# A change to a kernel

A Trainium2 kernel in Tile for eight cores. Each change is traced through the code before it is run; then its result is given, and at the end why.

## The inputs

From the reference program:

~~~python
D_MODEL = 1024
BATCH = 1
SEQ = 256
DEPTH = 2
N_Q_HEADS = 8
N_KV_HEADS = 2
HEAD_DIM = 128
Q_GROUP = N_Q_HEADS // N_KV_HEADS
ATTN_WIDTH = N_Q_HEADS * HEAD_DIM
KV_WIDTH = N_KV_HEADS * HEAD_DIM
ROPE_AXIS_DIM = HEAD_DIM // 2
ROPE_THETA = 10000.0
GRID_W = 64
Q_BLOCK = 128
LRU_WIDTH = D_MODEL
LRU_BLOCKS = 8
LRU_BLOCK_W = LRU_WIDTH // LRU_BLOCKS
CONV_WIDTH = 4
CONV_PAD_LEFT = 2
CONV_PAD_RIGHT = 1
LRU_C = 8.0
N_BRANCHES = 2
IN_WIDTH = ATTN_WIDTH + 2 * KV_WIDTH + 2 * LRU_WIDTH + N_BRANCHES * D_MODEL
D_FF = 2816
N_EXPERTS = 8
TOP_K = 2
EXPERT_FF = 3584
N_DENSE = (DEPTH + 1) // 2
N_MOE = DEPTH // 2
N_MOD = 6
NORM_EPS = 1e-6
kernel_name = "hybrid_rglru_gqa_axialrope_moe_encoder"
~~~

The reference program's inputs, by name, type and shape, before any split over the cores:

~~~text
x: bfloat16 [1, 256, 1024]
c: bfloat16 [1, 1024]
w_mod: bfloat16 [2, 1024, 6144]
b_mod: bfloat16 [2, 6144]
w_in: bfloat16 [2, 1024, 5632]
q_norm_gain: bfloat16 [2, 128]
k_norm_gain: bfloat16 [2, 128]
conv_w: bfloat16 [2, 4, 1024]
conv_b: bfloat16 [2, 1024]
lru_w_a: bfloat16 [2, 2, 8, 128, 128]
lru_b_a: bfloat16 [2, 2, 1024]
lru_w_x: bfloat16 [2, 2, 8, 128, 128]
lru_b_x: bfloat16 [2, 2, 1024]
lru_lambda: bfloat16 [2, 2, 1024]
w_o_attn: bfloat16 [2, 1024, 1024]
w_o_lru: bfloat16 [2, 1024, 1024]
w_out: bfloat16 [2, 1024, 1024]
ffn_w_gate: bfloat16 [1, 1024, 2816]
ffn_w_up: bfloat16 [1, 1024, 2816]
ffn_w_down: bfloat16 [1, 2816, 1024]
router_w: bfloat16 [1, 1024, 8]
router_b: bfloat16 [1, 8]
moe_w_gate: bfloat16 [1, 8, 1024, 3584]
moe_w_up: bfloat16 [1, 8, 1024, 3584]
moe_w_down: bfloat16 [1, 8, 3584, 1024]
final_gain: bfloat16 [1024]
~~~

## The kernel

This version passes the check below. Parts that the changes do not touch are left out, as marked.

~~~python
import math
from contextlib import ExitStack, contextmanager
import numpy as np
import ml_dtypes
import concourse.tile as tile
import concourse.bass as bass
from concourse import mybir
ALL = ("core_a", "core_b", "hbm")
BF = mybir.dt.bfloat16
F32 = mybir.dt.float32
ACT = mybir.ActivationFunctionType
OP = mybir.AluOpType
GROUPS = [list(range(8))]
EPS = 1e-6
P = 128
S = 256
def input_shard_spec():
    return {
        "w_mod": (None, None, ALL),
        "conv_w": (None, None, ALL),
        "conv_b": (None, ALL),
        "lru_w_a": (None, None, ALL, None, None),
        "lru_w_x": (None, None, ALL, None, None),
        "lru_b_a": (None, None, ALL),
        "lru_b_x": (None, None, ALL),
        "lru_lambda": (None, None, ALL),
        "w_o_attn": (None, None, ALL),
        "w_o_lru": (None, None, ALL),
        "w_out": (None, None, ALL),
        "ffn_w_gate": (None, None, ALL),
        "ffn_w_up": (None, None, ALL),
        "ffn_w_down": (None, ALL, None),
        "moe_w_gate": (None, ("core_a",), None, ("core_b", "hbm")),
        "moe_w_up": (None, ("core_a",), None, ("core_b", "hbm")),
        "moe_w_down": (None, ("core_a",), ("core_b", "hbm"), None),
    }
def _consts():
    f = np.arange(32)
    inv = np.exp(-math.log(10000.0) * (2.0 * f / 64)).astype(np.float32)
    t = np.arange(256)
    ang = np.stack([(t // 64)[:, None] * inv, (t % 64)[:, None] * inv], axis=1)
    cos = np.stack([np.cos(ang)] * 2, axis=2).reshape(256, 128)
    sin = np.stack([-np.sin(ang), np.sin(ang)], axis=2).reshape(256, 128)
    cos = cos.reshape(2, 128, 128).transpose(1, 0, 2).reshape(128, 256)
    sin = sin.reshape(2, 128, 128).transpose(1, 0, 2).reshape(128, 256)
    ident = np.eye(128)
    ones = np.ones((128, 128))
    sel = np.zeros((128, 2, 32))
    for p in range(128):
        for tt in range(2):
            sel[p, tt, (p % 16) * 2 + tt] = 1.0
    before = np.triu(np.ones((128, 128)), 1)
    cb = np.concatenate([ident, ones, sel.reshape(128, 64), before], axis=1).astype(ml_dtypes.bfloat16)
    iota8 = np.arange(8)
    rowc = np.arange(256) + 1
    cf = np.concatenate([ident, np.tile(iota8, (128, 1)), np.full((128, 2), -0.5), np.tile(rowc, (128, 1))], axis=1).astype(np.float32)
    cs = np.concatenate([cos, sin], axis=1).astype(np.float32)
    return cb, cf, cs
def kernel(tc, ins, outs):
    nc = tc.nc
    out = outs[0]
    V, A, G, T, SY = nc.vector, nc.scalar, nc.gpsimd, nc.tensor, nc.sync
    cb_np, cf_np, cs_np = _consts()
    cbd = nc.inline_tensor(cb_np, name="cb_const")
    cfd = nc.inline_tensor(cf_np, name="cf_const")
    csd = nc.inline_tensor(cs_np, name="cs_const")
    pid = nc.partition_id()
    with ExitStack() as es:
        es.enter_context(nc.allow_low_precision("bf16 operands"))
# ... lines 70 to 77 stand in the diff
                T.matmul(jp[:], ident, a, start=True, stop=True)
        bulk = []
        LAG = 4
        def load(o, i, paced=True):
            d = SY.dma_start(out=o, in_=i)
            if paced and len(bulk) >= LAG:
                tc.add_manual_dep(d.ins, bulk[-LAG].ins.name,
                                  mybir.DependencyInfo(mybir.DependencyClass.Sync, mybir.DependencyReason.DATA), reason="pace")
            bulk.append(d)
        open_ = []
        @contextmanager
        def exchange(outs):
            with tc.collective(replica_groups=GROUPS, shared_outs=outs, sems=len(outs)) as cc:
                open_.append((cc, iter(cc.sems)))
                yield
                open_.pop()
        def send(dst, src, **pattern):
            cc, it = open_[-1]
            sem = next(it)
            inc = cc.remote_dma_broadcast_einops(dst, src, remote_sem=sem, **pattern)
            cc.wait_inc(sem, inc, acquire=[dst])
        def all_gather(dst, src):
            send(dst, src, repeat="R p f -> S p R f")
        cb = pa.tile([P, 448], BF, name="cb")
        cf = pa.tile([P, 394], F32, name="cf")
        ident, ones = cb[:, 0:128], cb[:, 128:256]
        sel = cb[:, 256:320].rearrange("p (t m) -> p t m", t=2)
        before = cb[:, 320:448]
        identf, iota8, iotaS = cf[:, 0:128], cf[:, 128:136], cf[:, 138:394]
        mh_t = pa.tile([P, 2], F32, name="mhalf")
        G.memset(mh_t[:], -0.5)
        mhalf = mh_t[:]
        onesf = pa.tile([P, P], F32, name="onesf")
        G.memset(onesf[:], 1.0)
        modT = [pa.tile([P, 8, 6], F32, name=f"modT{l}") for l in range(2)]
        x3k = pa.tile([P, 8, S], BF, name="x3k")
        rwhl = pa.tile([P, 2, 8, 8], BF, name="rwhl")
        lcst = pa.tile([P, 8], F32, name="lcst")
        sc2p = pa.tile([P, 8], F32, name="sc2p")
        giota = pa.tile([P, 4], F32, name="giota")
        Wg, Wu, Wd = {}, {}, {}
        def moe_tile(pool, e, w):
            d, n = ((Wg, "Wg"), (Wu, "Wu"), (Wd, "Wd"))[w]
            d[e] = pool.tile([P, 7, 1024] if w == 2 else [P, 8, 896], BF, name=f"{n}{e}")
        def moe_load(e, w):
            t = (Wg, Wu, Wd)[w][e]
            src = ins[("moe_w_gate", "moe_w_up", "moe_w_down")[w]][0, e]
            for a in range(0, 8 if w < 2 else 7):
                load(t[:, a], src[a * 128:(a + 1) * 128])
        for e, w in ((0, 0), (0, 1), (0, 2), (1, 0)):
            moe_tile(pa, e, w)
        pw_cm = tc.sbuf_pool(name="pw", bufs=1, side="right")
        pw = pw_cm.__enter__()
        pl_cm = tc.sbuf_pool(name="pl0", bufs=1, side="left")
        pl0 = pl_cm.__enter__()
        pm_cm = tc.sbuf_pool(name="pmod", bufs=1, side="right")
        pmod = pm_cm.__enter__()
        share = {"h0": "T0", "h1": "T1"}
        def tmp(shape, dt, name, bufs=1):
            name = share.get(name, name)
            return pw.tile(shape, dt, name=name, tag=name, bufs=bufs)
# ... lines 139 to 142 left out
        SY.dma_start(out=rb[0][:], in_=ins["c"].rearrange("o (k p) -> (o k) p", p=P))
        A.dma_start(out=cb[:], in_=cbd[:, :])
        for a in range(0, 8, 4):
            load(wmod[0][:, a:a + 4, :], ins["w_mod"][0, a * 128:(a + 4) * 128].rearrange("(k p) f -> p k f", p=P), False)
        A.dma_start(out=rb[8][:], in_=ins["b_mod"].rearrange("l (k p) -> (l k) p", p=P))
        A.dma_start(out=xtok[:], in_=ins["x"][0].rearrange("(t p) f -> p t f", p=P))
# ... lines 149 to 154 left out
        def load_wo(l, w):
            for i, n in enumerate(["w_o_attn", "w_o_lru", "w_out"]):
# ... lines 157 to 159 left out
        def load_lru(l):
# ... lines 161 to 163 left out
            lruw.append(w)
# ... lines 165 to 175 left out
        for o_, i_ in ((cs[:], csd[:, :]),
                       (grow[:, 0], ins["q_norm_gain"].rearrange("(o l) d -> o l d", o=1).broadcast_to([P, 2, 128])),
                       (grow[:, 1], ins["k_norm_gain"].rearrange("(o l) d -> o l d", o=1).broadcast_to([P, 2, 128])),
# ... lines 179 to 183 left out
            SY.dma_start(out=o_, in_=i_)
        SY.dma_start(out=cf[:], in_=cfd[:, :])
# ... lines 186 to 190 left out
        SY.dma_start(out=rwt[:], in_=ins["router_w"][0].rearrange("(k p) e -> p k e", p=P))
        SY.dma_start(out=rbt[:], in_=ins["router_b"].broadcast_to([P, 8]))
# ... lines 193 to 201 left out
        def vec_rows(a, b):
            pr = ps([P, 104], BF)
            T.transpose(pr[:, 0:b - a], rb[a][:], ident[0:b - a, 0:b - a])
# ... lines 205 to 207 left out
        A.activation(out=cth[:], in_=vecs[:, 0:8], func=ACT.Tanh, scale=0.5)
        cact2 = pw.tile([P, 8], F32, name="cact2")
        V.scalar_tensor_tensor(out=cact2[:], in0=cth[:], scalar=1.0, in1=vecs[:, 0:8], op0=OP.add, op1=OP.mult)
        cact = pw.tile([P, 8, 2], BF, name="cact")
        V.tensor_scalar(out=cact[:, :, 0], in0=cact2[:], scalar1=0.5, scalar2=None, op0=OP.mult)
        V.scalar_tensor_tensor(out=cact[:, :, 1], in0=cact2[:], scalar=0.5, in1=cact[:, :, 0], op0=OP.mult, op1=OP.subtract)
        vec_rows(8, 104)
        sc, shbf, gown = [], [], []
        def do_mod(l):
            pm = ps([P, 6, 2])
# ... lines 218 to 221 left out
            V.reduce_sum(out=mine[:], in_=pm[:], axis=mybir.AxisListType.X)
            raw = raws[l]
            all_gather(raw[:], mine[:])
            m = modT[l]
            mf = m[:].rearrange("p a b -> p (a b)")
            V.tensor_tensor(out=mf, in0=raw[:].rearrange("p a b -> p (a b)"), in1=vecs[:, 8 + 48 * l:8 + 48 * (l + 1)], op=OP.add)
            s_ = pw.tile([P, 2, 8], F32, name=f"sc_{l}")
            for i, ty in enumerate((1, 4)):
                V.tensor_scalar(out=s_[:, i, :], in0=mf[:, ty * 8:ty * 8 + 8], scalar1=1.0, scalar2=None, op0=OP.add)
            sc.append(s_)
            b_ = pw.tile([P, 2, 8], BF, name=f"shb_{l}")
            for i, ty in enumerate((0, 3)):
                V.tensor_copy(out=b_[:, i, :], in_=mf[:, ty * 8:ty * 8 + 8])
            shbf.append(b_)
# ... lines 236 to 238 left out
            for i, ty in enumerate((2, 5)):
                V.tensor_scalar(out=gh[:, i:i + 1], in0=go[:, ty:ty + 1], scalar1=0.5, scalar2=None, op0=OP.mult)
            gown.append(gh)
        raws = [pw.tile([P, 8, 6], F32, name=f"modraw{l}") for l in range(2)]
        with exchange([raws[0][:]]):
# ... lines 244 to 246 left out
        for t in range(2):
            A.activation(out=jnk[:, t], in_=xtok[:, t], func=ACT.Square, accum_out=ss0[:, t:t + 1])
        V.tensor_scalar(out=ss0[:], in0=ss0[:], scalar1=1.0 / 1024, scalar2=EPS, op0=OP.mult, op1=OP.add)
        rs0 = pw.tile([P, 2], F32, name="rs0")
        G.tensor_tensor(out=rs0[:], in0=ss0[:], in1=mhalf, op=OP.pow)
        dg0 = pw.tile([P, 2, 128], F32, name="nm_d", tag="nm_d")
        for t in range(2):
            V.tensor_scalar(out=dg0[:, t], in0=ident, scalar1=rs0[:, t:t + 1], scalar2=None, op0=OP.mult)
        prw = ps([P, S])
        T.matmul(prw[:], onesf[:], dg0[:].rearrange("p t f -> p (t f)"), start=True, stop=True)
        rsb0 = pw.tile([P, S], F32, name="nm_rsb", tag="nm_rsb")
        A.activation(out=rsb0[:], in_=prw[:], func=ACT.Copy)
        xnT = pw.tile([P, 8, S], F32, name="agol", tag="agol")
        for kk in range(4):
            pt = ps([P, 2, S], BF)
            for i in range(2):
                for t in range(2):
                    k = 2 * kk + i
                    T.transpose(pt[:, i, t * 128:(t + 1) * 128], xtok[:, t, k * 128:(k + 1) * 128], ident)
            V.tensor_tensor(out=xnT[:, 2 * kk:2 * kk + 2, :], in0=pt[:], in1=rsb0[:].rearrange("p (o s) -> p o s", o=1).broadcast_to([P, 2, S]), op=OP.mult)
# ... lines 267 to 270 left out
        def diags(l):
            for j in range(4):
                V.tensor_scalar(out=diag[:, l, j], in0=ident, scalar1=vec2[:, 4 * l + j:4 * l + j + 1], scalar2=None, op0=OP.mult)
# ... lines 274 to 282 left out
        class Fold:
            def __init__(f, x, l, which):
# ... lines 285 to 287 left out
                for kk in range(3):
                    A.activation(out=f.sq[:, 2 * kk:2 * kk + 2], in_=x[:, 2 * kk:2 * kk + 2, :], func=ACT.Square)
# ... lines 290 to 297 left out
            def stats(f):
                pcol = ps([P, 2])
# ... lines 300 to 303 left out
                V.tensor_scalar(out=f.m[:], in0=pcol[:], scalar1=1.0 / 1024, scalar2=EPS, op0=OP.mult, op1=OP.add)
                f.rcol = tmp([P, 2], F32, "nm_r", 2)
                G.tensor_tensor(out=f.rcol[:], in0=f.m[:], in1=mhalf, op=OP.pow)
                f.em = tmp([P, 2], F32, "nm_e", 2)
                V.tensor_scalar(out=f.em[:], in0=f.m[:], scalar1=EPS, scalar2=None, op0=OP.mult)
                f.dg = tmp([P, 2, 128], F32, "nm_d")
                f.inv = tmp([P, 2], F32, "nm_i", 2)
                for t in range(2):
                    V.tensor_scalar(out=f.dg[:, t], in0=identf, scalar1=f.rcol[:, t:t + 1], scalar2=None, op0=OP.mult)
                V.tensor_tensor(out=f.inv[:], in0=f.m[:], in1=f.rcol[:], op=OP.mult)
            def rows(f):
                prow = ps([P, S])
                T.matmul(prow[:], onesf[:], f.dg[:].rearrange("p t f -> p (t f)"), start=True, stop=True)
                f.rsb = tmp([P, S], F32, "nm_rsb")
                A.activation(out=f.rsb[:], in_=prow[:], func=ACT.Copy)
                pin = ps([1, S])
                for t in range(2):
                    T.matmul(pin[:, t * 128:(t + 1) * 128], f.inv[:, t:t + 1], identf, start=True, stop=True)
                f.irow = tmp([1, S], BF, "nm_ir")
                A.activation(out=f.irow[:], in_=pin[:], func=ACT.Copy)
        def bias_row(l, which, w, n, name):
            r = pw.tile([1, n], BF, name=name)
            for a in range(0, n, 448):
                b = min(n, a + 448)
                p_ = ps([1, 448])
                for k in range(8):
                    T.matmul(p_[:, 0:b - a], shbf[l][:, which, k:k + 1], w(k)[:, a:b], start=(k == 0), stop=(k == 7))
                V.tensor_copy(out=r[:, a:b], in_=p_[:, 0:b - a])
            return r
        def update(psum, g, nx):
            src, dst = xown[cur[0]], xown[1 - cur[0]]
            xb = tmp([P, S], BF, "xb")
            V.scalar_tensor_tensor(out=xb[:], in0=psum[:], scalar=g, in1=src[:], op0=OP.mult, op1=OP.add)
            V.scalar_tensor_tensor(out=dst[:], in0=psum[:], scalar=g, in1=src[:], op0=OP.mult, op1=OP.add)
            cur[0] = 1 - cur[0]
            all_gather(nx[:], xb[:])
            warm(xb[:], 14)
            return nx
        def mixer(l, f, h, hlo, win, wo, brow, middle=None):
            agol = pw.tile([P, 2, 8, S], BF, name="agol", tag="agol")
            ag_m = pw.tile([P, 8, S], BF, name="sq", tag="sq")
            nx = x3k if l == 1 else pw.tile([P, 8, S], BF, name="xT", tag="xT", bufs=2)
# ... lines 346 to 348 left out
            with exchange(outs_):
                return mixer_(l, f, h, hlo, win, wo, brow, middle, agol, ag_m, nx)
        def mixer_(l, f, h, hlo, win, wo, brow, middle, agol, ag_m, nx):
            def proj(i, close=True):
                p_ = ps([P, S])
                for k in range(8):
                    T.matmul(p_[:], win[:, k, i, :], h[:, k, :], start=(k == 0), stop=(f is None and k == 7))
                if close:
                    bias(p_, i)
                return p_
            def bias(p_, i):
                if f is not None:
                    T.matmul(p_[:], brow[:, i * 128:(i + 1) * 128], f.irow[:], start=False, stop=True)
# ... lines 362 to 367 left out
            for t in range(2):
                p_ = ps([P, 3, 128])
# ... lines 370 to 375 left out
            bias(pxr, 0)
            for t in range(2):
                p_ = pq[t]
                if f is not None:
                    T.matmul(p_[:].rearrange("p a f -> p (a f)"), f.irow[:, t * 128:(t + 1) * 128], brow[:, 128:512], start=False, stop=False)
                for k in range(8):
                    T.matmul(p_[:, 0:2].rearrange("p a f -> p (a f)"), hlo[:, k, t * 128:(t + 1) * 128],
                             win[:, k, 1:3, :].rearrange("p a f -> p (a f)"), start=False, stop=(k == 7))
            xrp = tmp([P, 260], BF, "xrp")
            G.memset(xrp[:, 0:2], 0.0)
            G.memset(xrp[:, 258:260], 0.0)
# ... lines 387 to 390 left out
            pc = ps([P, S])
            for j in range(4):
                T.matmul(pc[:], diag[:, l, j], xrp[:, j:j + 256], start=(j == 0), stop=(j == 3))
            xc = tmp([P, S], BF, "xc")
            V.tensor_scalar(out=xc[:], in0=pc[:], scalar1=vec2[:, 8 + l:9 + l], scalar2=None, op0=OP.add)
            vt = tmp([P, 2, 128], BF, "vt")
            qkr = tmp([P, 2, 2, 128], F32, "qkr")
            for t in range(2):
                s2 = tmp([P, 2], F32, "s2", 2)
                jk = tmp([P, 128], BF, "jk", 2)
                for i in range(2):
                    A.activation(out=jk[:], in_=pq[t][:, i], func=ACT.Square, accum_out=s2[:, i:i + 1])
                V.tensor_scalar(out=s2[:], in0=s2[:], scalar1=1.0 / 128, scalar2=EPS if f is None else f.em[:, t:t + 1], op0=OP.mult, op1=OP.add)
                r2 = tmp([P, 2], F32, "r2", 2)
                G.tensor_tensor(out=r2[:], in0=s2[:], in1=mhalf, op=OP.pow)
                t1 = tmp([P, 2, 128], F32, "t1_q", 2)
                V.tensor_tensor(out=t1[:], in0=pq[t][:, 0:2], in1=gcos[:, l, t], op=OP.mult)
# ... lines 408 to 411 left out
                V.tensor_tensor(out=t1[:], in0=t1[:], in1=t2[:], op=OP.add)
                for i in range(2):
                    V.tensor_scalar(out=qkr[:, t, i], in0=t1[:, i], scalar1=r2[:, i:i + 1], scalar2=None, op0=OP.mult)
                A.activation(out=vt[:, t], in_=pq[t][:, 2], func=ACT.Copy, scale=1.0 if f is None else f.rcol[:, t:t + 1])
            thr = tmp([P, 2, S], F32, "thr")
            thi = tmp([P, 2, S], F32, "thi")
            for d in range(2):
                for g_, o_, q_ in ((0, thr, 2 * l + d), (2, thi, 4 + 2 * l + d)):
                    p_ = ps([P, S])
                    T.matmul(p_[:], lruw[l][:, g_ + d, :], xc[:], start=True, stop=True)
                    A.activation(out=o_[:, d], in_=p_[:], func=ACT.Tanh, scale=0.5, bias=hb[:, q_:q_ + 1])
            pgs = [proj(4), proj(5)]
            qkT = tmp([P, 2, S], F32, "qkT")
            pqk = ps([P, 2, S])
            for t in range(2):
                for i in range(2):
                    T.transpose(pqk[:, i, t * 128:(t + 1) * 128], qkr[:, t, i], identf)
            V.tensor_copy(out=qkT[:], in_=pqk[:])
            pt = tmp([P, 2, S], BF, "pT")
            ptp = ps([P, 2, S], BF)
            psc = ps([P, 2, S])
            for t in range(2):
                T.matmul(psc[:, t], qkT[:, 0, t * 128:(t + 1) * 128], qkT[:, 1], start=True, stop=True)
            pgs.append(proj(6))
            mx = tmp([P, 2], F32, "mx", 2)
            V.reduce_max(out=mx[:], in_=psc[:], axis=mybir.AxisListType.X)
# ... lines 438 to 440 left out
            for t in range(2):
                ex = A.activation(out=pe[:, t], in_=psc[:, t], func=ACT.Exp, scale=128 ** -0.5, bias=mx[:, t:t + 1], accum_out=sm[:, t:t + 1])
            V.reciprocal(out=sm[:], in_=sm[:])
            pn = tmp([P, 2, S], BF, "pn")
            for t in range(2):
                V.tensor_scalar(out=pn[:, t], in0=pe[:, t], scalar1=sm[:, t:t + 1], scalar2=None, op0=OP.mult)
                for c in range(2):
                    T.transpose(ptp[:, c, t * 128:(t + 1) * 128], pn[:, t, c * 128:(c + 1) * 128], ident)
            V.tensor_copy(out=pt[:], in_=ptp[:])
            po = ps([P, S])
            for c in range(2):
                T.matmul(po[:], vt[:, c], pt[:, c], start=(c == 0), stop=(c == 1))
            ot = tmp([P, S], BF, "ot")
            A.activation(out=ot[:], in_=po[:], func=ACT.Copy)
            ag_o, ag_l = agol[:, 0], agol[:, 1]
            all_gather(ag_o, ot[:])
# ... lines 457 to 459 left out
            for d in range(2):
                q_ = 2 * l + d
                A.activation(out=a_[:, d], in_=thr[:, d], func=ACT.Exp, scale=c4n[:, q_:q_ + 1], bias=c4n[:, q_:q_ + 1])
                A.activation(out=Tt[:, d], in_=thr[:, d], func=ACT.Tanh, scale=c2[:, q_:q_ + 1], bias=c2b[:, q_:q_ + 1])
                V.scalar_tensor_tensor(out=thi[:, d], in0=thi[:, d], scalar=1.0, in1=xc[:], op0=OP.add, op1=OP.mult)
                V.scalar_tensor_tensor(out=thi[:, d], in0=a_[:, d], scalar=1.0, in1=thi[:, d], op0=OP.add, op1=OP.mult)
            xg = tmp([P, S], F32, "xg")
            if f is None:
                A.activation(out=xg[:], in_=pgs[0][:], func=ACT.Copy)
# ... lines 469 to 471 left out
            A.activation(out=g2[:], in_=xg[:], func=ACT.Square, scale=math.sqrt(0.044715))
            V.scalar_tensor_tensor(out=g2[:], in0=g2[:], scalar=1.0, in1=xg[:], op0=OP.add, op1=OP.mult)
            gth = tmp([P, S], F32, "gth")
            last_tanh = []
            lt = A.activation(out=gth[:], in_=g2[:], func=ACT.Tanh, scale=math.sqrt(2.0 / math.pi))
            V.scalar_tensor_tensor(out=gth[:], in0=gth[:], scalar=1.0, in1=xg[:], op0=OP.add, op1=OP.mult)
            last_tanh.append(lt)
            gts = []
            for i in range(2):
                pg_ = pgs[1 + i]
                t_ = tmp([P, S], F32, f"gt{i}")
                if f is None:
                    lt = A.activation(out=t_[:], in_=pg_[:], func=ACT.Tanh, scale=0.5)
                else:
                    V.tensor_tensor(out=t_[:], in0=pg_[:], in1=f.rsb[:], op=OP.mult)
                    lt = A.activation(out=t_[:], in_=t_[:], func=ACT.Tanh, scale=0.5)
                gts.append(t_)
                last_tanh.append(lt)
            sq_ = A.activation(out=thr[:], in_=Tt[:], func=ACT.Sqrt)
            for o_ in last_tanh + [ex]:
                tc.add_manual_dep(sq_.ins, o_.ins.name, mybir.DependencyInfo(mybir.DependencyClass.NoSync, mybir.DependencyReason.DATA), reason="table order")
            hs = []
            for d in range(2):
                V.tensor_tensor(out=thi[:, d], in0=thr[:, d], in1=thi[:, d], op=OP.mult)
                h_ = Tt[:, d]
                if d == 0:
                    V.tensor_tensor_scan(out=h_, data0=a_[:, d], data1=thi[:, d], initial=0.0, op0=OP.mult, op1=OP.add)
                else:
                    V.tensor_tensor_scan(out=h_[:, ::-1], data0=a_[:, d, ::-1], data1=thi[:, d, ::-1], initial=0.0, op0=OP.mult, op1=OP.add)
                hs.append(h_)
            V.tensor_tensor(out=hs[0], in0=hs[0], in1=hs[1], op=OP.add)
            yl = tmp([P, S], BF, "yl")
            V.scalar_tensor_tensor(out=yl[:], in0=hs[0], scalar=0.25, in1=gth[:], op0=OP.mult, op1=OP.mult)
            all_gather(ag_l, yl[:])
            for i, ag in enumerate((ag_o, ag_l)):
                py = ps([P, S])
                for k in range(8):
                    T.matmul(py[:], wo[:, i, k, :], ag[:, k, :], start=(k == 0), stop=(k == 7))
                V.scalar_tensor_tensor(out=gts[i][:], in0=gts[i][:], scalar=1.0, in1=py[:], op0=OP.add, op1=OP.mult)
# ... lines 511 to 513 left out
            V.tensor_tensor(out=mg[:], in0=gts[0][:], in1=gts[1][:], op=OP.add)
            all_gather(ag_m[:], mg[:])
            warm(mg[:], 14)
            pm = ps([P, S])
# ... lines 518 to 520 left out
        def middle0():
# ... lines 522 to 525 left out
            pto = ps([P, S], BF)
            for t in range(2):
                T.transpose(pto[:, t * 128:(t + 1) * 128], xot[:, t], ident)
# ... lines 529 to 534 left out
        V.tensor_copy(out=xw[:], in_=xnT[:, 7])
        warm(xw[:], 12)
        h0lo = pw.tile([P, 8, S], BF, name="hlo", tag="hlo")
        m0f = modT[0][:].rearrange("p a b -> p (a b)")
        nsh = pw.tile([P, 8], F32, name="nsh")
        V.tensor_scalar(out=nsh[:], in0=m0f[:, 0:8], scalar1=-1.0, scalar2=None, op0=OP.mult)
        for k in range(8):
            h_last = V.tensor_scalar(out=h0[:, k], in0=xnT[:, k], scalar1=sc[0][:, 0, k:k + 1], scalar2=m0f[:, k:k + 1], op0=OP.mult, op1=OP.add)
        with tc.issue_after(h_last.ins):
            pr2 = ps([P, 22], BF)
            T.transpose(pr2[:], rows2[0:22, :], ident[0:22, 0:22])
# ... lines 546 to 551 left out
            A.activation(out=sp_e[:], in_=sp_a[:], func=ACT.Exp)
            sp_l = pw.tile([P, 4], F32, name="sp_l")
            A.activation(out=sp_l[:], in_=sp_e[:], func=ACT.Ln, bias=1.0)
# ... lines 555 to 558 left out
            V.tensor_tensor(out=c4[:], in0=sp_m[:], in1=sp_l[:], op=OP.add)
# ... lines 560 to 568 left out
        for k in range(8):
            hm = tmp([P, S], F32, "t1_q", 2)
            A.activation(out=hm[:], in_=h0[:, k], func=ACT.Identity, bias=nsh[:, k:k + 1])
# ... lines 572 to 575 left out
        pm_cm.__exit__(None, None, None)
        pb_cm = tc.sbuf_pool(name="pb", bufs=1, side="right", reuse_waits="tile")
        pb = pb_cm.__enter__()
# ... lines 579 to 584 left out
        m1f = modT[1][:].rearrange("p a b -> p (a b)")
        V.tensor_scalar(out=sc2p[:], in0=m1f[:, 32:40], scalar1=1.0, scalar2=None, op0=OP.add)
        rwf = pw.tile([P, 8, 8], F32, name="rwf")
        V.tensor_tensor(out=rwf[:], in0=rwt[:], in1=sc2p[:].rearrange("p (k o) -> p k o", o=1).broadcast_to([P, 8, 8]), op=OP.mult)
        V.tensor_copy(out=rwhl[:, 0], in_=rwf[:])
        V.tensor_tensor(out=rwhl[:, 1], in0=rwf[:], in1=rwhl[:, 0], op=OP.subtract)
        V.tensor_tensor(out=rwf[:], in0=rwt[:], in1=m1f[:, 24:32].rearrange("p (k o) -> p k o", o=1).broadcast_to([P, 8, 8]), op=OP.mult)
        rss = pw.tile([P, 8], F32, name="rss")
        V.reduce_sum(out=rss[:], in_=rwf[:].rearrange("p k e -> p e k"), axis=mybir.AxisListType.X)
        plc = ps([P, 8])
        T.matmul(plc[:], onesf[:], rss[:], start=True, stop=True)
        V.tensor_tensor(out=lcst[:], in0=plc[:], in1=rbt[:], op=OP.add)
        f = Fold(x1, 0, 1)
        rcv = pw.tile([P, 8, S], BF, name="hlo", tag="hlo")
        x2 = pw.tile([P, 8, S], BF, name="xT", tag="xT", bufs=2)
        ffx = exchange([rcv[:], x2[:]])
        ffx.__enter__()
        hid = pw.tile([P, 3, S], BF, name="fhid")
        gu = []
        def ffn_in(j, br=False):
            w_ = 128 if j < 2 else 96
            for p_, wt, b_ in zip(gu[j], (wfg, wfu), (bfg, bfu)):
                if br:
                    T.matmul(p_[0:w_, :], b_[:, j * 128:j * 128 + w_], f.irow[:], start=False, stop=True)
                else:
                    for k in range(8):
                        T.matmul(p_[0:w_, :], wt[:, k, j * 128:j * 128 + w_], f.h[:, k, :], start=(k == 0), stop=False)
        for j in range(2):
            gu.append([ps([P, S]), ps([P, S])])
            ffn_in(j)
            if j == 0:
                f.stats()
        f.rows()
        for j in range(3):
            w_ = 128 if j < 2 else 96
            if j == 2:
                gu.append([ps([P, S]), ps([P, S])])
                ffn_in(2)
            ffn_in(j, True)
            pg, pu = gu[j]
            g_ = tmp([P, S], F32, "t1_q", 2)
            V.tensor_tensor(out=g_[0:w_], in0=pg[0:w_], in1=f.rsb[0:w_], op=OP.mult)
            th = tmp([P, S], F32, f"gt{j % 2}")
            A.activation(out=th[0:w_], in_=g_[0:w_], func=ACT.Tanh, scale=0.5)
            u_ = tmp([P, S], F32, "t2_q", 2)
            V.tensor_tensor(out=u_[0:w_], in0=pu[0:w_], in1=f.rsb[0:w_], op=OP.mult)
            V.tensor_tensor(out=u_[0:w_], in0=u_[0:w_], in1=g_[0:w_], op=OP.mult)
            V.scalar_tensor_tensor(out=hid[0:w_, j, :], in0=th[0:w_], scalar=1.0, in1=u_[0:w_], op0=OP.add, op1=OP.mult)
        part = pw.tile([P, 8, S], BF, name="hT", tag="hT")
        for o in range(4):
            pd = ps([P, 2, S])
            for i in range(2):
                for j in range(3):
                    w_ = 128 if j < 2 else 96
                    T.matmul(pd[:, i], wfd[0:w_, j, (2 * o + i) * 128:(2 * o + i + 1) * 128], hid[0:w_, j, :], start=(j == 0), stop=(j == 2))
            if o % 2 == 0:
                V.tensor_copy(out=part[:, 2 * o:2 * o + 2, :], in_=pd[:])
            else:
                A.activation(out=part[:, 2 * o:2 * o + 2, :], in_=pd[:], func=ACT.Copy)
        send(rcv[:], part[:], rearrange="R p S f -> S p R f")
        brow = bias_row(1, 0, lambda k: win1[:, k].rearrange("p a f -> p (a f)"), 896, "brow")
        psum = ps([P, S])
        for r in range(8):
            T.matmul(psum[:], ident, rcv[:, r, :], start=(r == 0), stop=(r == 7))
        update(psum, gown[0][:, 1:2], x2)
        ffx.__exit__(None, None, None)
        pl_cm.__exit__(None, None, None)
        pm1 = es.enter_context(tc.sbuf_pool(name="pm1", bufs=1, side="left", reuse_waits="tile"))
        for w in (1, 2):
            moe_tile(pm1, 1, w)
            moe_load(1, w)
        f = Fold(x2, 1, 0)
        mixer(1, f, f.h, None, win1, wo1, brow)
        pb_cm.__exit__(None, None, None)
        pw_cm.__exit__(None, None, None)
# ... lines 660 to 665 stand in the diff
            return pc_.tile(shape, dt, name=name, tag=name, bufs=bufs)
        for e in (2, 3):
# ... lines 668 to 675 stand in the diff
            for i in range(2):
# ... lines 677 to 693 stand in the diff
        for t in range(2):
# ... lines 695 to 701 stand in the diff
        for i in range(2):
            V.tensor_tensor(out=hit[:, i], in0=giota[:].rearrange("p (o e) -> p o e", o=1).broadcast_to([P, 2, 4]),
# ... lines 704 to 725 stand in the diff
        A.activation(out=dth[:], in_=df[:], func=ACT.Tanh, scale=0.5)
        cw = ct([P, 2, 4], F32, "cw")
        V.tensor_tensor(out=cw[:], in0=hit[:, 0], in1=hit[:, 1], op=OP.subtract)
# ... lines 729 to 862 stand in the diff
~~~

## The check

Each version is built for the chip and then run in the instruction-level simulator with its race detector on. The run must end, and the outputs must be finite and agree with the reference within bounds. A version can fail by a data race, a semaphore race, a deadlock, NaN or inf, wrong values, a read of memory that it has not written, or a refusal by the build. The simulator fills memory that was never written with NaN and refuses most reads of bytes that still belong to an earlier tile. Tile gives a tile its slot at its first write; tiles of one tag take their slots in the order in which the code first writes them, while other ready work may be reordered; a deadlock over slots is found when the kernel is built.

## Change 1, to the kernel above

~~~diff
--- before.py
+++ after.py
@@ -70,8 +70,13 @@
         pa = es.enter_context(tc.sbuf_pool(name="pa", bufs=1, side="left"))
         pp_cm = tc.psum_pool(name="pp", bufs=7)
         ppool = [pp_cm.__enter__()]
+        turn = [0, False]
         def ps(shape, dt=F32):
-            return ppool[0].tile(shape, dt, name="ps", tag="ps")
+            tag = "ps"
+            if turn[1]:
+                turn[0] += 1
+                tag = ("ps", "psb")[turn[0] % 2]
+            return ppool[0].tile(shape, dt, name="ps", tag=tag)
         def warm(a, n):
             jp = ppool[0].tile([P, 256], F32, name="warm", tag="warm", bufs=1)
             for _ in range(n):
@@ -660,6 +665,7 @@
         pp_cm.__exit__(None, None, None)
         pp = es.enter_context(tc.psum_pool(name="pp2", bufs=4, reuse_waits="tile"))
         ppool[0] = pp
+        turn[1] = True
         pc_cm = tc.sbuf_pool(name="pc", bufs=1, side="left", reuse_waits="tile")
         pc_ = pc_cm.__enter__()
         def ct(shape, dt, name, bufs=1):
@@ -668,8 +674,11 @@
             for w in range(3):
                 moe_tile(pc_, e, w)
                 moe_load(e, w)
-        xo = pa.tile([P, 8, 32], BF, name="xo")
+        xo = ct([P, 8, 32], BF, "xo")
         V.tensor_copy(out=xo[:], in_=x3k[:, :, bass.ds(pid * 32, 32)])
+        yr = ct([P, 2, 1024], BF, "yr")
+        tail = exchange([yr[:]])
+        tail.__enter__()
         xp = x3k[:].rearrange("p k (q t) -> p k t q", t=2)
         pl = ps([P, 2, 8])
         for t in range(2):
@@ -677,17 +686,23 @@
                 for k in range(8):
                     T.matmul(pl[:, t], xp[:, k, t], rwhl[:, i, k], start=(i == 0 and k == 0), stop=(i == 1 and k == 7))
         ss = ct([P, 2], F32, "ss")
-        ptk = []
         xtk = ct([P, 2, 1024], BF, "xtk")
-        for t in range(2):
-            p_ = ps([P, 1024], BF)
-            for k in range(8):
-                T.transpose(p_[:, k * 128:(k + 1) * 128], xp[:, k, t], ident)
-            A.activation(out=xtk[:, t], in_=p_[:], func=ACT.Square, accum_out=ss[:, t:t + 1])
-            ptk.append(p_)
-        V.tensor_scalar(out=ss[:], in0=ss[:], scalar1=1.0 / 1024, scalar2=EPS, op0=OP.mult, op1=OP.add)
         rs = ct([P, 2], F32, "rs")
-        G.tensor_tensor(out=rs[:], in0=ss[:], in1=mhalf, op=OP.pow)
+        def token_major(dst, stats):
+            pts = []
+            for t in range(2):
+                p_ = ps([P, 1024], BF)
+                for k in range(8):
+                    T.transpose(p_[:, k * 128:(k + 1) * 128], xp[:, k, t], ident)
+                if stats:
+                    A.activation(out=dst[:, t], in_=p_[:], func=ACT.Square, accum_out=ss[:, t:t + 1])
+                pts.append(p_)
+            if stats:
+                V.tensor_scalar(out=ss[:], in0=ss[:], scalar1=1.0 / 1024, scalar2=EPS, op0=OP.mult, op1=OP.add)
+                G.tensor_tensor(out=rs[:], in0=ss[:], in1=mhalf, op=OP.pow)
+            A.activation(out=dst[:, 0], in_=pts[0][:], func=ACT.Copy, scale=rs[:, 0:1])
+            return lambda: V.tensor_scalar(out=dst[:, 1], in0=pts[1][:], scalar1=rs[:, 1:2], scalar2=None, op0=OP.mult)
+        second = token_major(xtk, True)
         lg = ct([P, 2, 8], F32, "lg")
         m8 = ct([P, 2, 8], F32, "m8")
         ix = ct([P, 2, 8], mybir.dt.uint32, "ix")
@@ -695,7 +710,6 @@
             V.scalar_tensor_tensor(out=lg[:, t], in0=pl[:, t], scalar=rs[:, t:t + 1], in1=lcst[:], op0=OP.mult, op1=OP.add)
             V.max(out=m8[:, t], in_=lg[:, t])
             V.max_index(out=ix[:, t], in_max=m8[:, t], in_values=lg[:, t])
-            A.activation(out=xtk[:, t], in_=ptk[t][:], func=ACT.Copy, scale=rs[:, t:t + 1])
         ixf = ct([P, 2, 2], F32, "ixf")
         V.tensor_copy(out=ixf[:], in_=ix[:, :, 0:2])
         hit = ct([P, 2, 2, 4], BF, "hit")
@@ -704,22 +718,37 @@
                             in1=ixf[:, :, i:i + 1].broadcast_to([P, 2, 4]), op=OP.is_equal)
         M = ct([P, 2, 4], BF, "M")
         V.tensor_tensor(out=M[:], in0=hit[:, 0], in1=hit[:, 1], op=OP.add)
+        second()
         pcm = ps([P, 3, 4])
         T.matmul(pcm[:, 0], before, M[:, 0], start=True, stop=True)
         T.matmul(pcm[:, 1], ones, M[:, 0], start=True, stop=False)
         T.matmul(pcm[:, 1], before, M[:, 1], start=False, stop=True)
         T.matmul(pcm[:, 2], ones, M[:, 0], start=True, stop=False)
         T.matmul(pcm[:, 2], ones, M[:, 1], start=False, stop=True)
-        il = ct([1, 4], mybir.dt.int32, "il")
-        V.tensor_copy(out=il[:], in_=pcm[0:1, 2])
         s1 = ct([P, 2, 4], F32, "s1")
         V.scalar_tensor_tensor(out=s1[:], in0=pcm[:, 0:2], scalar=1.0, in1=M[:], op0=OP.add, op1=OP.mult)
-        def b64(a):
-            return a.rearrange("p t (e o) -> p t e o", o=1).broadcast_to([P, 2, 4, 64])
-        oh = ct([P, 2, 4, 64], BF, "oh")
-        for t in range(2):
-            V.tensor_tensor(out=oh[:, t:t + 1], in0=iotaS[:, 0:64].rearrange("p (o e s) -> p o e s", o=1, e=1).broadcast_to([P, 1, 4, 64]),
-                            in1=s1[:, t:t + 1].rearrange("p t (e o) -> p t e o", o=1).broadcast_to([P, 1, 4, 64]), op=OP.is_equal)
+        def bW(a, w):
+            return a.rearrange("p t (e o) -> p t e o", o=1).broadcast_to([P, a.shape[1], 4, w])
+        def one_hot(dst, w, first):
+            for t in range(2):
+                V.tensor_tensor(out=dst[:, t:t + 1], in0=iotaS[:, first:first + w].rearrange("p (o e s) -> p o e s", o=1, e=1).broadcast_to([P, 1, 4, w]),
+                                in1=bW(s1[:, t:t + 1], w), op=OP.is_equal)
+        oh = ct([P, 2, 4, 128], BF, "oh")
+        one_hot(oh, 128, 0)
+        WID = (64, 96, 112, 128, 160, 256)
+        nmx = ct([1, 1], F32, "nmx")
+        V.reduce_max(out=nmx[:], in_=pcm[0:1, 2], axis=mybir.AxisListType.X)
+        il = ct([1, 1], mybir.dt.int32, "il")
+        idf = ct([1, 1], F32, "idf")
+        V.tensor_scalar(out=idf[:], in0=nmx[:], scalar1=float(WID[0]), scalar2=None, op0=OP.is_gt)
+        for w in WID[1:-1]:
+            V.scalar_tensor_tensor(out=idf[:], in0=nmx[:], scalar=float(w), in1=idf[:], op0=OP.is_gt, op1=OP.add)
+        V.tensor_copy(out=il[:], in_=idf[:])
+        ET = mybir.EngineType
+        engs = [ET.PE, ET.Activation, ET.DVE]
+        sel_ = nc.values_load(il[0:1, 0:1], engines=engs, min_val=0, max_val=len(WID) - 1)
+        swi = {g: sel_ for g in engs}
+        tc.switch_hint(swi, len(WID), label="moe")
         df = ct([P, 2, 1], F32, "df")
         V.tensor_tensor(out=df[:], in0=m8[:, :, 0:1], in1=m8[:, :, 1:2], op=OP.subtract)
         dth = ct([P, 2, 1], F32, "dth")
@@ -729,134 +758,117 @@
         V.tensor_tensor(out=cw[:], in0=cw[:], in1=dth[:].broadcast_to([P, 2, 4]), op=OP.mult)
         V.tensor_tensor(out=cw[:], in0=cw[:], in1=M[:], op=OP.add)
         V.tensor_scalar(out=cw[:], in0=cw[:], scalar1=0.25, scalar2=None, op0=OP.mult)
-        sh2 = m1f[:, 24:32]
-        def modulate(dst, src, k):
-            if k % 2 == 0:
-                A.activation(out=dst, in_=src, func=ACT.Identity, scale=sc2p[:, k:k + 1], bias=sh2[:, k:k + 1])
+        sh2, gate2 = m1f[:, 24:32], m1f[:, 40:48]
+        def gather(dst, hot, tok, w):
+            n = 4 * w
+            for k in range(8):
+                p_ = ps([P, n])
+                for t in range(2):
+                    T.matmul(p_[:], tok[:, t, k * 128:(k + 1) * 128], hot[:, t].rearrange("p e s -> p (e s)"), start=(t == 0), stop=(t == 1))
+                if k % 2 == 0:
+                    A.activation(out=dst[:, k, 0:n], in_=p_[:], func=ACT.Identity, scale=sc2p[:, k:k + 1], bias=sh2[:, k:k + 1])
+                else:
+                    V.tensor_scalar(out=dst[:, k, 0:n], in0=p_[:], scalar1=sc2p[:, k:k + 1], scalar2=sh2[:, k:k + 1], op0=OP.mult, op1=OP.add)
+        def weights(dst, hot, w):
+            cwo = ct([P, 2, 4, 128], BF, "hid", 2)
+            V.tensor_tensor(out=cwo[:, :, :, 0:w], in0=hot[:], in1=bW(cw[:], w), op=OP.mult)
+            p_ = ps([w, 4, 2, 128], BF)
+            for e in range(4):
+                for t in range(2):
+                    T.transpose(p_[:, e, t], cwo[:, t, e, 0:w], ident)
+            V.tensor_copy(out=dst, in_=p_[:])
+        hs = ct([P, 8, 512], BF, "hs")
+        gather(hs, oh, xtk, 128)
+        C = ct([P, 4, 2, 128], BF, "C")
+        weights(C[:], oh, 128)
+        yp = x3k[:].rearrange("p k s -> p (k s)").rearrange("p (t f) -> p t f", t=2)
+        def split(n, w):
+            m = -(-n // (512 // w))
+            return [(n * i // m, n * (i + 1) // m) for i in range(m)]
+        def experts(w, stride, hs, C, accs=None, first=True, last=True):
+            ysA = ct([P, 2, 1024], BF, "xtk")
+            ysB = ct([P, 2, 1024], BF, "ysB")
+            ys = [ysA[:, 0], ysA[:, 1], ysB[:, 0], ysB[:, 1]]
+            for e in range(4):
+                he = hs[:, :, e * stride:e * stride + w]
+                hid = ct([P, 7, 128], BF, "hid", 2)
+                for a, b in split(7, w):
+                    pg, pu = ps([P, b - a, w]), ps([P, b - a, w])
+                    for p_, wt in ((pg, Wg), (pu, Wu)):
+                        for j in range(a, b):
+                            for k in range(8):
+                                T.matmul(p_[:, j - a], wt[e][:, k, j * 128:(j + 1) * 128], he[:, k], start=(k == 0), stop=(k == 7))
+                    th = ct([P, 512], F32, "oh")[:, 0:(b - a) * w].rearrange("p (j s) -> p j s", s=w)
+                    A.activation(out=th, in_=pg[:], func=ACT.Tanh, scale=0.5)
+                    t1 = ct([P, 512], F32, "mt1")[:, 0:(b - a) * w].rearrange("p (j s) -> p j s", s=w)
+                    V.scalar_tensor_tensor(out=t1, in0=th, scalar=1.0, in1=pg[:], op0=OP.add, op1=OP.mult)
+                    V.tensor_tensor(out=hid[:, a:b, 0:w], in0=t1, in1=pu[:], op=OP.mult)
+                for i_, (a, b) in enumerate(split(8, w)):
+                    py = ps([P, b - a, w])
+                    for d in range(a, b):
+                        for j in range(7):
+                            T.matmul(py[:, d - a], Wd[e][:, j, d * 128:(d + 1) * 128], hid[:, j, 0:w], start=(j == 0), stop=(j == 6))
+                    for d in range(a, b):
+                        A.activation(out=he[:, d], in_=py[:, d - a], func=ACT.Copy, scale=gate2[:, d:d + 1])
+                pt = ps([w, 1024], BF)
+                for d in range(8):
+                    T.transpose(pt[:, d * 128:(d + 1) * 128], he[:, d], ident)
+                A.activation(out=ys[e][0:w, 0:512], in_=pt[:, 0:512], func=ACT.Copy)
+                V.tensor_copy(out=ys[e][0:w, 512:1024], in_=pt[:, 512:1024])
+            for t in range(2):
+                for hf in range(2):
+                    acc = accs[2 * t + hf] if accs else ps([P, 512])
+                    for e in range(4):
+                        T.matmul(acc[:], C[0:w, e, t], ys[e][0:w, hf * 512:(hf + 1) * 512], start=(first and e == 0), stop=(last and e == 3))
+                    o_ = yp[:, t, hf * 512:(hf + 1) * 512]
+                    if not last:
+                        pass
+                    elif hf == 0:
+                        V.tensor_copy(out=o_, in_=acc[:])
+                    else:
+                        A.activation(out=o_, in_=acc[:], func=ACT.Copy)
+        for arm in tc.Switch(swi, len(WID), hint="moe"):
+            w = WID[arm]
+            if w <= 128:
+                turn[1] = True
+                experts(w, 128, hs, C)
             else:
-                V.tensor_scalar(out=dst, in0=src, scalar1=sc2p[:, k:k + 1], scalar2=sh2[:, k:k + 1], op0=OP.mult, op1=OP.add)
-        acc = [[pp.tile([P, 512], F32, name="acc", tag="acc", bufs=4) for _ in range(2)] for _ in range(2)]
-        def transposed_weights(w, dst, n):
-            p_ = ps([64, n, 2, 128], BF)
-            for e in range(n):
-                for t in range(2):
-                    T.transpose(p_[:, e, t], w[:, t, e], ident)
-            V.tensor_copy(out=dst, in_=p_[:])
-        hs = ct([P, 8, 256], BF, "hs")
-        for kk in range(4):
-            pgt = ps([P, 2, 256])
-            for i in range(2):
-                k = 2 * kk + i
-                for t in range(2):
-                    T.matmul(pgt[:, i], xtk[:, t, k * 128:(k + 1) * 128], oh[:, t].rearrange("p e s -> p (e s)"), start=(t == 0), stop=(t == 1))
-            for i in range(2):
-                modulate(hs[:, 2 * kk + i], pgt[:, i], 2 * kk + i)
-        cwo = ct([P, 2, 4, 64], BF, "cwo")
-        V.tensor_tensor(out=cwo[:], in0=oh[:], in1=b64(cw[:]), op=OP.mult)
-        C = ct([64, 4, 2, 128], BF, "C")
-        transposed_weights(cwo, C[:], 4)
-        def expert(e, h, c, first):
-            pg = ps([P, 7, 64])
-            pu = ps([P, 7, 64])
-            for p_, w in ((pg, Wg), (pu, Wu)):
-                for j in range(7):
-                    for k in range(8):
-                        T.matmul(p_[:, j], w[e][:, k, j * 128:(j + 1) * 128], h(k), start=(k == 0), stop=(k == 7))
-            th = ct([P, 7, 64], F32, "mth")
-            A.activation(out=th[:], in_=pg[:], func=ACT.Tanh, scale=0.5)
-            t1 = ct([P, 7, 64], F32, "mt1")
-            V.scalar_tensor_tensor(out=t1[:], in0=th[:], scalar=1.0, in1=pg[:], op0=OP.add, op1=OP.mult)
-            hid = ct([P, 7, 64], BF, "hid", 2)
-            V.tensor_tensor(out=hid[:], in0=t1[:], in1=pu[:], op=OP.mult)
-            py = ps([P, 8, 64])
-            for d in range(8):
-                for j in range(7):
-                    T.matmul(py[:, d], Wd[e][:, j, d * 128:(d + 1) * 128], hid[:, j], start=(j == 0), stop=(j == 6))
-            yT = ct([P, 8, 64], BF, "yT", 2)
-            A.activation(out=yT[:], in_=py[:], func=ACT.Copy)
-            pt = ps([64, 1024], BF)
-            for d in range(8):
-                T.transpose(pt[:, d * 128:(d + 1) * 128], yT[:, d], ident)
-            ys = ct([64, 1024], BF, "ys", 2)
-            A.activation(out=ys[:, 0:512], in_=pt[:, 0:512], func=ACT.Copy)
-            V.tensor_copy(out=ys[:, 512:1024], in_=pt[:, 512:1024])
-            for t in range(2):
-                for hf in range(2):
-                    T.matmul(acc[t][hf][:], c[:, t], ys[:, hf * 512:(hf + 1) * 512], start=first, stop=False)
-        for e in range(4):
-            expert(e, lambda k: hs[:, k, e * 64:(e + 1) * 64], C[:, e], e == 0)
-        ET = mybir.EngineType
-        cnts = [nc.values_load(il[0:1, e:e + 1], engines=[ET.PE, ET.Activation, ET.DVE, ET.Pool], min_val=0, max_val=256) for e in range(4)]
-        def overflow(e, b):
-            if b == 4:
-                return
-            with tc.If(cnts[e] > 64 * b):
-                oj = ct([P, 2, 1, 64], BF, "oj")
-                V.tensor_tensor(out=oj[:], in0=s1[:, :, e:e + 1].rearrange("p t (e o) -> p t e o", o=1).broadcast_to([P, 2, 1, 64]),
-                                in1=iotaS[:, 64 * b:64 * b + 64].rearrange("p (o e s) -> p o e s", o=1, e=1).broadcast_to([P, 2, 1, 64]), op=OP.is_equal)
-                cj = ct([P, 2, 1, 64], BF, "cj")
-                V.tensor_tensor(out=cj[:], in0=oj[:], in1=cw[:, :, e:e + 1].rearrange("p t (e o) -> p t e o", o=1).broadcast_to([P, 2, 1, 64]), op=OP.mult)
-                hj = ct([P, 8, 64], BF, "hj")
-                pgt = ps([P, 8, 64])
-                for k in range(8):
-                    for t in range(2):
-                        T.matmul(pgt[:, k], xtk[:, t, k * 128:(k + 1) * 128], oj[:, t, 0], start=(t == 0), stop=(t == 1))
-                for k in range(8):
-                    modulate(hj[:, k], pgt[:, k], k)
-                cT = ct([64, 1, 2, 128], BF, "cT")
-                transposed_weights(cj, cT[:], 1)
-                expert(e, lambda k: hj[:, k], cT[:, 0], False)
-                overflow(e, b + 1)
-        for e in range(4):
-            overflow(e, 1)
-        zr = ct([1, 512], BF, "zr")
-        G.memset(zr[:], 0.0)
-        for t in range(2):
-            for hf in range(2):
-                T.matmul(acc[t][hf][:], zr[:, 0:128], zr[:], start=False, stop=True)
-        yp = x3k[:].rearrange("p k s -> p (k s)").rearrange("p (t f) -> p t f", t=2)
-        for t in range(2):
-            V.tensor_copy(out=yp[:, t, 0:512], in_=acc[t][0][:])
-            A.activation(out=yp[:, t, 512:1024], in_=acc[t][1][:], func=ACT.Copy)
-        pc_cm.__exit__(None, None, None)
-        pd_ = es.enter_context(tc.sbuf_pool(name="pd", bufs=1, side="left", reuse_waits="tile"))
-        gain_bc = pd_.tile([32, 1024], BF, name="gain_bc")
+                turn[1] = False
+                w2 = w - 128
+                accs = [pp.tile([P, 512], F32, name="acc", tag="psb") for _ in range(4)]
+                experts(128, 128, hs, C, accs, True, False)
+                xt2 = ct([P, 2, 1024], BF, "xtk")
+                token_major(xt2, False)()
+                oh2 = ct([P, 2, 4, w2], BF, "oh")
+                one_hot(oh2, w2, 128)
+                weights(C[0:w2], oh2, w2)
+                gather(hs, oh2, xt2, w2)
+                experts(w2, w2, hs, C, accs, False, True)
+        turn[1] = True
+        send(yr[:], yp, rearrange="R (S b) t f -> S (R b) t f")
+        tail.__exit__(None, None, None)
+        gain_bc = ct([32, 1024], BF, "ysB")
         SY.dma_start(out=gain_bc[:], in_=ins["final_gain"].rearrange("(o f) -> o f", o=1).broadcast_to([32, 1024]))
-        yr = pd_.tile([P, 2, 1024], BF, name="yr")
-        fall = pd_.tile([32, 8, 1024], BF, name="fall")
-        tail = exchange([yr[:], fall[:]])
-        tail.__enter__()
-        send(yr[:], yp, rearrange="R (S b) t f -> S (R b) t f")
-        xr_ = pd_.tile([32, 1024], F32, name="xr_")
-        g2r = pd_.tile([32, 1024], F32, name="g2r")
+        pf = [ps([32, 512]) for _ in range(2)]
+        st = ct([32, 2], F32, "st")
+        junk = ct([32, 1024], F32, "xtk")
         for hf in range(2):
-            px = ps([32, 512], BF)
-            pgx = ps([32, 512])
             for kk in range(4):
-                k = hf * 4 + kk
-                T.transpose(px[:, kk * 128:(kk + 1) * 128], xo[:, k, :], ident)
-                dg = pd_.tile([P, P], F32, name="dg", tag="dg", bufs=2)
-                V.tensor_scalar(out=dg[:], in0=identf, scalar1=modT[1][:].rearrange("p a b -> p (a b)")[:, 40 + k:41 + k], scalar2=None, op0=OP.mult)
-                T.matmul(pgx[:, kk * 128:(kk + 1) * 128], onesf[:, 0:32], dg[:], start=True, stop=True)
-            V.tensor_copy(out=xr_[:, hf * 512:(hf + 1) * 512], in_=px[:])
-            V.tensor_copy(out=g2r[:, hf * 512:(hf + 1) * 512], in_=pgx[:])
-        xf = pd_.tile([32, 1024], F32, name="xf")
-        st = pd_.tile([32, 2], F32, name="st")
-        junk = pd_.tile([32, 1024], F32, name="junk")
-        for hf in range(2):
-            pf = ps([32, 512])
-            for t in range(2):
-                T.matmul(pf[:], sel[:, t, :], yr[:, t, hf * 512:(hf + 1) * 512], start=(t == 0), stop=(t == 1))
-            sl = slice(hf * 512, (hf + 1) * 512)
-            V.tensor_tensor(out=xf[:, sl], in0=pf[:], in1=g2r[:, sl], op=OP.mult)
-            V.tensor_tensor(out=xf[:, sl], in0=xf[:, sl], in1=xr_[:, sl], op=OP.add)
-            A.activation(out=junk[:, sl], in_=xf[:, sl], func=ACT.Square, accum_out=st[:, hf:hf + 1])
-        rf = pd_.tile([32, 1], F32, name="rf")
+                T.matmul(pf[hf][:, kk * 128:(kk + 1) * 128], xo[:, 4 * hf + kk, :], ident, start=True, stop=False)
+            for t in range(2):
+                T.matmul(pf[hf][:], sel[:, t, :], yr[:, t, hf * 512:(hf + 1) * 512], start=False, stop=(t == 1))
+            A.activation(out=junk[:, hf * 512:(hf + 1) * 512], in_=pf[hf][:], func=ACT.Square, accum_out=st[:, hf:hf + 1])
+        rf = ct([32, 1], F32, "rf")
         V.tensor_tensor(out=rf[:], in0=st[:, 0:1], in1=st[:, 1:2], op=OP.add)
         V.tensor_scalar(out=rf[:], in0=rf[:], scalar1=1.0 / 1024, scalar2=EPS, op0=OP.mult, op1=OP.add)
         G.tensor_tensor(out=rf[:], in0=rf[:], in1=mhalf[0:32, 0:1], op=OP.pow)
-        fo = pd_.tile([32, 1024], BF, name="fo")
-        V.scalar_tensor_tensor(out=fo[:], in0=xf[:], scalar=rf[:], in1=gain_bc[:], op0=OP.mult, op1=OP.mult)
-        all_gather(fall[:], fo[:])
-        tail.__exit__(None, None, None)
+        fo = ct([32, 1024], BF, "C")
+        for hf in range(2):
+            sl = slice(hf * 512, (hf + 1) * 512)
+            V.scalar_tensor_tensor(out=fo[:, sl], in0=pf[hf][:], scalar=rf[:], in1=gain_bc[:, sl], op0=OP.mult, op1=OP.mult)
+        pc_cm.__exit__(None, None, None)
+        pd_ = es.enter_context(tc.sbuf_pool(name="pd", bufs=1, side="left", reuse_waits="tile"))
+        fall = pd_.tile([32, 8, 1024], BF, name="fall")
+        with exchange([fall[:]]):
+            all_gather(fall[:], fo[:])
         SY.dma_start(out=out[0].rearrange("(r p) f -> p r f", p=32), in_=fall[:])
~~~

### Trace

1. Hunks in order.
 - `ps` alternates the tags "ps" and "psb" when `turn[1]` is set. The pool `pp2` has bufs=4.
 - `xo` moves from `pa` to `pc_`. `yr` moves to `pc_`, and `tail` opens early.
 - `token_major` replaces the transposes and scaling of `xtk`.
 - `one_hot`, `oh` of 128 slots, the count maximum `nmx`, the index `idf`/`il`, and a switch hint are added.
 - `gather`, `weights`, `split` and `experts` replace the 64-slot expert path and the `If` overflow. The tags "hid", "oh", "xtk", "ysB", "C" and "mt1" are shared.
 - The tail puts residual and MoE output into one PSUM bank `pf[hf]`. `fo` takes tag "C", and `fall` sits alone in `pd`.

2. PSUM slots. "ps" × 4 plus "psb" × 4 makes 8 banks, and a bank holds 2 KiB per partition. `p_` of `gather` is 4·128 fp32 = 2048 B. `pt` is 1024 bf16 = 2048 B. `p_` of `weights` is 4·2·128 bf16 = 2048 B. In the wide arms `turn[1] = False` leaves "ps" for temporaries, while four `acc` tiles fill "psb". The inner loop holds `pg`, `pu`, `py` and `pt` at most, so four "ps" slots suffice.

3. Does `split` ever overflow a bank? w=64: 512//64=8, m=1, 7·64=448 columns. w=96: 5, m=2, pieces 3 and 4, 384. w=112: 4, pieces 3 and 4, 448. w=128: 4·128=512. For the eight output chunks, w=64 gives 512 and the others give 4·w ≤ 512. w2=32 gives 8·32=256. All fit.

4. Switch index. `idf` counts `> 64`, then `> 96, 112, 128, 160`, so it runs 0 to 5 against six widths. 64 tokens take arm 0, 65 take arm 1, 161 and above take arm 5. `reduce_max` reads `pcm[0:1, 2]`, the four totals. The arms use only T, A and V, which match `engs`; `token_major(xt2, False)` skips the `G` power. The internals of `tc.Switch` are not visible here.

5. Slot numbering. `iotaS` starts at 1, and `s1 = (pcm + 1)·M`, so `one_hot(oh, 128, 0)` matches 1..128 and `one_hot(oh2, w2, 128)` matches 129 upward. `he` uses stride 128 first and w2 second, agreeing with what `gather` packed. `C[0:w]` is written by `weights(C[0:w2], ...)` before the second `experts`.

6. Shared tags, one slot each, but two for "hid". `ysA` takes "xtk" after the first `gather`, `xt2` after the first combination, and the second `ysA` after the second `gather`. "oh" runs `oh`, `th`, `oh2`, `th`, and each successor comes after the last read of its predecessor in the code. `hs` is overwritten by `he[:, d] = py·gate2` only after that expert's gate and up matmuls. No circular wait appears.

7. Unwritten data. Reads of `ys[e][0:w]`, `C[0:w]`, `hid[:, j, 0:w]` and `cwo[..., 0:w]` match the widths written. `x3k` is overwritten through `yp` only with `last`, after the transposes of `xp` and the copy into `xo`.

8. Space.
 - Weights: 12·14336 = 172032 B.
 - Named `pa` tiles, with 32 B rounding: 896+1600+32+512+384+4096+256+96 = 7872.
 - Large `pc` tiles: xo 512, yr 4096, xtk 4096, ysB 4096, hs 8192, C 2048, oh 2048, mt1 2048, hid 4096 = 31232.
 - Small ones: 14·32+3·64 = 640.
 - The sum is 211776 against about 208 KiB (about 212,800), leaving about 1,000 B. Tiles in omitted lines could alter this; from the printed lines it fits.

9. `fo` is read by `all_gather(fall[:], fo[:])` after `pc_cm.__exit__`. Does `fall` cover `fo`? `fall` needs 16384 B at the foot of the reused region. The expert weights were created there first and take 86016 B, so with slots in creation order the two do not meet. A release depends on all accessors of its tile. Whether the builder objects to an access after the exit is not shown, so nothing is decided on that.

10. Tail. The residual goes in by
 `T.matmul(pf[hf][:, kk * 128:(kk + 1) * 128], xo[:, 4 * hf + kk, :], ident, start=True, stop=False)`
 for kk = 0..3, then
 `T.matmul(pf[hf][:], sel[:, t, :], yr..., start=False, stop=(t == 1))`.
 Operands are legal: lhsT [128,32], rhs [128,128], output [32,128]. `pf[hf]` is [32,512] fp32, exactly one bank in quadrant 0. Do the four `start=True` matmuls leave four open sums? The Trainium skill's PSUM page says a first matmul clears the written bits of the whole 2 KiB bank over the quadrants it writes, and sets bits only for its own columns.

11. Bits by hand, hf = 0. After kk=0, columns 0–127 are set. kk=1 clears all 512, then sets 128–255. kk=2 leaves only 256–383. kk=3 leaves only 384–511. Data of columns 0–383 stays, with its bits clear. Then t=0 with `start=False` overwrites columns 0–383 and adds only on 384–511; t=1 adds everywhere. hf = 1 repeats this in its own bank.

12. Could something restore the bits? No matmul lies between kk=3 and t=0 on `pf[hf]`, and MATMULs complete in program order. A reordering among the four residual matmuls would still spare only one block. The earlier `pcm` is a different case: the group in `pcm[:, 1]` ends before `pcm[:, 2]` starts and gets no later addition. So six of eight 128-column blocks hold the MoE term without the residual `xo`.

13. Effect. `junk` accumulates the wrong squares into `st`, `rf` is wrong too, and `fo` reads `pf` directly. All values are written and finite, and no wait is missing, so neither NaN nor a race follows from this.

14. Weighing. By the page's rule the residual is lost in every arm and on every schedule, in three quarters of the output columns. The read of `fo` after its pool's exit and the narrow space sum are possible earlier refusals, but the printed lines do not establish either. The forecast is finite output that disagrees with the reference.

Verdict before the run: it gives wrong values (chance of passing: 14 in 100).

### Result

The version deadlocked.

~~~text
concourse.bass_interp.DeadlockException: Deadlock detected!
Core 0, ins I-8535, BassTilePoolBoundary (release boundary of pool pc) from kernel.py::869 deadlocked waiting for instruction I-8542, InstRemoteDMABroadcastHostgenTriggerAnt from kernel.py::102 to complete in instruction I-8535
Core 0, ins I-8535, BassTilePoolBoundary (release boundary of pool pc) from kernel.py::869 deadlocked waiting for instruction I-9280, BassTileRelease from test.py::544 to start in instruction I-8535
Core 0, ins I-8536, BassTilePoolBoundary (alloc boundary of pool pd) from kernel.py::870 deadlocked waiting for instruction I-8535, BassTilePoolBoundary (release boundary of pool pc) from kernel.py::869 to start in instruction I-8536
Core 0, ins I-8540, InstRemoteDMABroadcastHostgenTriggerAnt from kernel.py::95 deadlocked waiting for instruction I-8536, BassTilePoolBoundary (alloc boundary of pool pd) from kernel.py::870 to complete in instruction I-8540
Core 0, ins I-8542, InstRemoteDMABroadcastHostgenTriggerAnt from kernel.py::102 deadlocked waiting for instruction I-8536, BassTilePoolBoundary (alloc boundary of pool pd) from kernel.py::870 to complete in instruction I-8542
Core 0, ins I-8542, InstRemoteDMABroadcastHostgenTriggerAnt from kernel.py::102 deadlocked waiting for instruction I-8540, InstRemoteDMABroadcastHostgenTriggerAnt from kernel.py::95 to complete in instruction I-8542
Core 0, ins I-8543, InstRemoteWaitInc from kernel.py::103 deadlocked waiting for instruction I-8536, BassTilePoolBoundary (alloc boundary of pool pd) from kernel.py::870 to complete in instruction I-8543
Core 0, ins I-8543, InstRemoteWaitInc from kernel.py::103 deadlocked waiting for instruction I-8542, InstRemoteDMABroadcastHostgenTriggerAnt from kernel.py::102 
~~~

## Trying a fix

I-8535, the release boundary of `pc` at kernel.py::869, waits for I-8542, the broadcast sent from kernel.py::102, and for a tile release, I-9280. I-8542 in turn waits for I-8536, the alloc boundary of `pd` at 870, which waits for I-8535. The last line is cut. The change set this off with `fo = ct([32, 1024], BF, "C")`: `all_gather(fall[:], fo[:])` reads `fo` from `pc_` after its exit and writes `fall` in `pd_`, so each pool waits for the other. With `fall` in `pd_`, the source must outlive `pc_`. `fall` cannot join `pc_` (16384 B against about 1,000 B left in step 8), nor can 2048 B more. `yp`, in `pa`, is dead once sent. Other printed exits leave no such reader. Steps 10 to 12 hold as well, so the residual order is mended too.

~~~diff
--- before.py
+++ after.py
@@ -854,8 +854,8 @@
         junk = ct([32, 1024], F32, "xtk")
         for hf in range(2):
+            for t in range(2):
+                T.matmul(pf[hf][:], sel[:, t, :], yr[:, t, hf * 512:(hf + 1) * 512], start=(t == 0), stop=False)
             for kk in range(4):
-                T.matmul(pf[hf][:, kk * 128:(kk + 1) * 128], xo[:, 4 * hf + kk, :], ident, start=True, stop=False)
-            for t in range(2):
-                T.matmul(pf[hf][:], sel[:, t, :], yr[:, t, hf * 512:(hf + 1) * 512], start=False, stop=(t == 1))
+                T.matmul(pf[hf][:, kk * 128:(kk + 1) * 128], xo[:, 4 * hf + kk, :], ident, start=False, stop=(kk == 3))
             A.activation(out=junk[:, hf * 512:(hf + 1) * 512], in_=pf[hf][:], func=ACT.Square, accum_out=st[:, hf:hf + 1])
         rf = ct([32, 1], F32, "rf")
@@ -863,5 +863,5 @@
         V.tensor_scalar(out=rf[:], in0=rf[:], scalar1=1.0 / 1024, scalar2=EPS, op0=OP.mult, op1=OP.add)
         G.tensor_tensor(out=rf[:], in0=rf[:], in1=mhalf[0:32, 0:1], op=OP.pow)
-        fo = ct([32, 1024], BF, "C")
+        fo = yp[0:32, 0]
         for hf in range(2):
             sl = slice(hf * 512, (hf + 1) * 512)
@@ -871,4 +871,4 @@
         fall = pd_.tile([32, 8, 1024], BF, name="fall")
         with exchange([fall[:]]):
-            all_gather(fall[:], fo[:])
+            all_gather(fall[:], fo)
         SY.dma_start(out=out[0].rearrange("(r p) f -> p r f", p=32), in_=fall[:])
~~~

With `fo` in `x3k`, every reader of a `pc_` tile comes before its exit, so the ring of waits opens and no byte is added. Writing `fo` has to wait until the first send has read `yp`, an ordinary dependency. One full-width start per bank now precedes the eight-block residual, so no bits are lost. What remains is a race or wrong value in the new switch arms that the deadlock hid; a pass is likelier than not. Chance of passing: 77 in 100.

The patched version passed the check.

The run confirms that moving `fo` to `yp[0:32, 0]` opens the ring; the patched version was not run on a chip. The patch cures the fault and keeps the change's pools. The reordered PSUM matmuls were not tested alone, so the need for them rests on the rule of steps 10 to 12 and not on this run. They give up the chance to add the residual before `yr` arrives; `start=(kk == 0)` in the old order would keep it, resting on queue order.

## Why change 1 failed

A release boundary waits for the accesses to the closing pool's tiles. The message shows it waiting for the broadcast that reads `fo` and for a tile release, and shows the alloc boundary of `pd` waiting for that release boundary. The broadcast, which writes `fall`, waits for the alloc boundary and so closes the ring. Before the change `fo` and `fall` were both `pd_` tiles, so no broadcast needed a tile from each side of the exit.

On a chip. The build stops while the instructions are being ordered, so no program exists and nothing reaches a chip.

The trace in hindsight. Step 9 stood at the fault, then ended "nothing is decided on that". It asked whether `fall` covers `fo` in bytes, and took disjoint bytes as a comfort. Listing waits instead would have shown the ring, given that a pool opened after the exit on the closed pool's bytes waits for it.

Step 14 then ranked this as a possible earlier refusal below the PSUM fault, though it holds on every schedule. Step 6's "No circular wait appears" covered shared tags, not pool boundaries.

Steps 10 to 12 rest on the PSUM page's rule, and their count of six blocks out of eight is right by it, but that outcome was not run. The patched version does not have this second fault. Step 8 recounts to the same 211776 B.

To carry over. When a change moves a tile into a pool that is closed before another pool opens, list every access to that tile after the close and check whether any of them needs a tile of the newly opened pool, directly or through something it waits for. The reported waits run between instructions and the two pool boundaries, so disjoint bytes of the two tiles, `fo` and `fall`, do not prove the pools independent.
